# A change to a kernel

A Trainium2 kernel in raw Bass. Each change is traced through the code before it is run; then its result is given, and at the end why.

## The inputs

From the reference program:

~~~python
D_MODEL = 2048
BATCH = 1
SEQ = 256
DEPTH = 2
CHUNK = 64
N_MIXERS = 2
HEAD_DIM = 64
N_HEADS = D_MODEL // HEAD_DIM
N_KV_HEADS = N_HEADS // 8
GROUP = N_HEADS // N_KV_HEADS
WINDOW = 128
WINDOW_CHUNKS = WINDOW // CHUNK
QKV_DIM = (N_HEADS + 2 * N_KV_HEADS) * HEAD_DIM
ROPE_THETA = 10000.0
LRU_WIDTH = D_MODEL
GATE_BLOCKS = 8
GATE_BLOCK_W = LRU_WIDTH // GATE_BLOCKS
CONV_WIDTH = 4
LRU_C = 8.0
D_FF = 4 * D_MODEL
NORM_EPS = 1e-6
NEG_INF = -1e30
kernel_name = "hybrid_swa_sink_rglru_sqrelu_trunk"
_drawn_inputs = setup_inputs
def setup_inputs(seed: int = 0) -> dict:
    key = jax.random.key(seed)
    ks = iter(jax.random.split(key, 32))
    n_a = (DEPTH + N_MIXERS - 1) // N_MIXERS
    n_b = DEPTH // N_MIXERS
    f32 = jnp.float32
    def nrm(shape, fan_in):
        return jax.random.normal(next(ks), shape, f32) * (fan_in ** -0.5)
    def small(shape, s=0.01):
        return jax.random.normal(next(ks), shape, f32) * s
    x = jax.random.normal(next(ks), (BATCH, SEQ, D_MODEL), f32)
    mix_norm = 1.0 + small((DEPTH, D_MODEL), 0.05)
    mlp_norm = 1.0 + small((DEPTH, D_MODEL), 0.05)
    final_norm = 1.0 + small((D_MODEL,), 0.05)
    a_w_qkv = nrm((n_a, D_MODEL, QKV_DIM), D_MODEL)
    a_b_qkv = small((n_a, QKV_DIM))
    a_sinks = jax.random.normal(next(ks), (n_a, N_HEADS), f32) * 0.5
    a_w_o = nrm((n_a, N_HEADS * HEAD_DIM, D_MODEL), N_HEADS * HEAD_DIM)
    a_b_o = small((n_a, D_MODEL))
    b_w_in = nrm((n_b, D_MODEL, 2 * LRU_WIDTH), D_MODEL)
    b_b_in = small((n_b, 2 * LRU_WIDTH))
    b_conv_w = nrm((n_b, CONV_WIDTH, LRU_WIDTH), CONV_WIDTH)
    b_conv_b = small((n_b, LRU_WIDTH))
    b_gate_a_w = nrm((n_b, GATE_BLOCKS, GATE_BLOCK_W, GATE_BLOCK_W), GATE_BLOCK_W)
    b_gate_a_b = small((n_b, LRU_WIDTH))
    b_gate_x_w = nrm((n_b, GATE_BLOCKS, GATE_BLOCK_W, GATE_BLOCK_W), GATE_BLOCK_W)
    b_gate_x_b = small((n_b, LRU_WIDTH))
    u = jax.random.uniform(next(ks), (n_b, LRU_WIDTH), f32, 0.9, 0.999)
    base = u ** (1.0 / LRU_C)
    b_lambda = jnp.log(base) - jnp.log1p(-base)
    b_w_out = nrm((n_b, LRU_WIDTH, D_MODEL), LRU_WIDTH)
    b_b_out = small((n_b, D_MODEL))
    mlp_w_up = nrm((DEPTH, D_MODEL, D_FF), D_MODEL)
    mlp_w_down = nrm((DEPTH, D_FF, D_MODEL), D_FF)
    return {"x": x, "mix_norm": mix_norm, "mlp_norm": mlp_norm, "final_norm": final_norm,
            "a_w_qkv": a_w_qkv, "a_b_qkv": a_b_qkv, "a_sinks": a_sinks, "a_w_o": a_w_o, "a_b_o": a_b_o,
            "b_w_in": b_w_in, "b_b_in": b_b_in, "b_conv_w": b_conv_w, "b_conv_b": b_conv_b,
            "b_gate_a_w": b_gate_a_w, "b_gate_a_b": b_gate_a_b, "b_gate_x_w": b_gate_x_w,
            "b_gate_x_b": b_gate_x_b, "b_lambda": b_lambda, "b_w_out": b_w_out, "b_b_out": b_b_out,
            "mlp_w_up": mlp_w_up, "mlp_w_down": mlp_w_down}
def setup_inputs(seed=0):
    import zlib
    import numpy as np
    out = dict(_drawn_inputs(seed))
    spreads = {}
    factors = {'a_b_qkv': 3.539,
     'a_sinks': 8.0,
     'a_b_o': 3.611,
     'b_b_in': 3.978,
     'b_conv_b': 3.937,
     'b_gate_a_b': 64.0,
     'b_gate_x_b': 29.208,
     'b_b_out': 8.0}
    for name, (base, spread) in spreads.items():
        noise = np.random.default_rng([zlib.crc32(name.encode()), seed]).standard_normal(out[name].shape)
        drawn = base * np.exp(spread * noise) if base else spread * noise
        out[name] = __import__('jax').numpy.asarray(drawn.astype(out[name].dtype))
    for name, factor in factors.items():
        out[name] = (out[name] * factor).astype(out[name].dtype)
    return out
~~~

## The kernel

This version passes the check below. Parts that the changes do not touch are left out, as marked.

~~~python
from contextlib import ExitStack, contextmanager
import numpy as np
import concourse.bass as bass
from concourse import mybir
F32 = mybir.dt.float32
F32R = mybir.dt.float32r
ALU = mybir.AluOpType
ACT = mybir.ActivationFunctionType
AX_X = mybir.AxisListType.X
PART = 128
TOK = 256
D = 2048
KT = D // PART
# ... lines 14 to 22 left out
SCALE = HD ** -0.5
CH_KT = 4
PAIR_N = 256
CHUNKS = KT // CH_KT
WARM_UP = 17
SLOTS = 2 * CHUNKS
Q_QKV = (HEADS + 2 * KV_HEADS) * HD // 512
Q_WO = D // 512
Q_MLP = GROUPS * 2 * (D // 512)
# ... lines 32 to 38 left out
QUADS = QB_MLP1 + Q_MLP
PAIRS = D // PAIR_N
# ... lines 41 to 52 left out
def late_done(q):
    return q * SLOTS + 7
class Count:
    def __init__(self, sem):
        self.sem, self.fixed, self.moving = sem, 0, None
    def up(self, instruction):
        instruction.then_inc(self.sem, 1)
# ... lines 60 to 64 left out
def repeat(eng, start, stop, count=None, per_turn=0):
# ... lines 66 to 70 left out
    with eng.Fori(start, stop) as i:
        turn = (i - start) * per_turn if start else i * per_turn
        count.moving = turn if moving is None else moving + turn
# ... lines 74 to 77 left out
def build(nc, x_l, vec_d, const_d, w_qkv, w_o, w_in, ga_w, gx_w, w_out, w_up, w_down, out_l):
    rows = "(kt p) n -> p kt n"
# ... lines 80 to 85 left out
    ga_v = ga_w[0].rearrange("b (kt p) n -> p (b kt) n", p=PART)
    gx_v = gx_w[0].rearrange("b (kt p) n -> p (b kt) n", p=PART)
    ctx = ExitStack()
    with ctx:
        def sb(name, shape, dt=F32, at=ctx):
            return at.enter_context(nc.sbuf_tensor(name, shape, dt))
        def sem(name):
            return ctx.enter_context(nc.semaphore(name))
        h = sb("h", [PART, KT, TOK])
        xn = sb("xn", [PART, 2, KT, TOK], F32R)
        mid = sb("mid", [PART, 2, KT, TOK], F32R)
        w_raw = sb("w_raw", [PART, SLOTS, CH_KT, PAIR_N])
# ... lines 98 to 102 left out
        sq = sb("sq", [PART, 2, TOK])
        acc = sb("acc", [PART, 2, TOK])
        rstd = sb("rstd", [PART, TOK])
        rms = sb("rms", [PART, TOK])
        vec = sb("vec", [PART, VEC_N])
        const = sb("const", [PART, 770])
        ones = sb("ones", [PART, PART])
        eps = sb("eps", [PART, 1])
        cos, sin = const[:, 0:TOK], const[:, TOK:2 * TOK]
        swap, ident, head_rows = const[:, 512:640], const[:, 640:768], const[:, 768:770]
# ... lines 113 to 115 left out
        before = ExitStack()
        first_sq = sb("first_sq", [PART, KT, TOK], F32, before)
# ... lines 118 to 137 left out
        th = sb("th", [PART, 2, TOK])
        decay = sb("decay", [PART, 2, TOK])
        lru = sb("lru", [PART, 12, KT])
        hf = h[:, :, :].rearrange("p k t -> p (k t)")
        places = {}
        at = 0
        for name, size in (("vt", 640), ("unused", 384), ("prob", 1024), ("qa", 512), ("qb", 512), ("stat", 56),
                           ("neg_sinks", 64)):
            places[name] = hf[:, at:at + size]
            at += size
        vt, qa, qb = (places[name].rearrange("p (b t) -> p b t", b=2) for name in ("vt", "qa", "qb"))
        prob, neg_sinks = places["prob"], places["neg_sinks"]
        late_prob = hf[:, 2048:3072]
# ... lines 151 to 156 stand in the diff
        raw_loaded = [sem(f"raw_loaded{i}") for i in range(SLOTS)]
        gain_loaded, vec_loaded, const_loaded = sem("gain_loaded"), sem("vec_loaded"), sem("const_loaded")
        x_loaded = [sem(f"x_loaded{i}") for i in range(4)]
        x_again, x_again_rest = sem("x_again"), sem("x_again_rest")
        hi_ready, lo_ready, wts_used = sem("hi_ready"), sem("lo_ready"), sem("wts_used")
        half_copied, psum_free = sem("half_copied"), sem("psum_free")
        h_ready, xn_hi, xn_ready = sem("h_ready"), sem("xn_hi"), sem("xn_ready")
        sq_ready, acc_ready = sem("sq_ready"), sem("acc_ready")
        consts_set = sem("consts_set")
        stats_done, rms_ready = sem("stats_done"), sem("rms_ready")
        dve_step, act_step = sem("dve_step"), sem("act_step")
        relu_ready, squared = sem("relu_ready"), sem("squared")
        mid_hi, mid_ready = sem("mid_hi"), sem("mid_ready")
        zeros_set = sem("zeros_set")
        qkv_scaled, rope_terms = sem("qkv_scaled"), sem("rope_terms")
        rope_in, roped = sem("rope_in"), sem("roped")
        kswapped, k_hi, k_ready = sem("kswapped"), sem("k_hi"), sem("k_ready")
        vt_ready, v_transposed, v_read = sem("vt_ready"), sem("v_transposed"), sem("v_read")
        vcur_hi, vcur_ready = sem("vcur_hi"), sem("vcur_ready")
        q_hi, q_ready, scored = sem("q_hi"), sem("q_ready"), sem("scored")
        max_ready, exp_done, probs_ready = sem("max_ready"), sem("exp_done"), sem("probs_ready")
        transposed, pt_hi, pt_ready = sem("transposed"), sem("pt_hi"), sem("pt_ready")
        att_done, att_out_hi = sem("att_done"), sem("att_out_hi")
        gate_loaded, gate_hi_ready, gate_ready = sem("gate_loaded"), sem("gate_hi_ready"), sem("gate_ready")
        gates_done, y_scaled, gelu_ready = sem("gates_done"), sem("y_scaled"), sem("gelu_ready")
        sig_done, decay_in, root_done = sem("sig_done"), sem("decay_in"), sem("root_done")
        y_ready, y_sq, z_ready, y_tanh = sem("y_ready"), sem("y_sq"), sem("z_ready"), sem("y_tanh")
        x_scaled, xb_ready, tap_ready = sem("x_scaled"), sem("xb_ready"), sem("tap_ready")
        xc_ready, xc_hi, xc_lo = sem("xc_ready"), sem("xc_hi"), sem("xc_lo")
# ... lines 186 to 191 stand in the diff
            return ap.unsqueeze(1).to_broadcast([rows, 2, TOK])
        def h_pair(j):
            return h[:, bass.ds(j * 2, 2), :]
        swapped = x3.rearrange("p (b t) -> p b t", b=2)
        key_places = ((0, 0, qa), (1, 1, qa), (0, 1, swapped), (1, 0, swapped))
        def key_out(part, head, side):
            return kpad[:, part, :, side, HD:HD + TOK].rearrange("p (b s) t -> p b s t", s=2)[:, :, head, :]
        def att_place(part, j):
            return mid[:, part, bass.ds(j * 2, 2), :].rearrange("p b (c t) -> p c b t", c=4)
        def v_twice(part):
            return vcur[:, part, :, :].rearrange("p c (s d) -> p c s d", s=2)
        block = ctx.enter_context(nc.Block())
        @block.sync
        def _(sp):
            def load(q, half_i, s, view, row_tile, column):
                if not (isinstance(q, int) and q == 0):
                    sp.wait_ge(lo_ready, (q - 1) * SLOTS + half_i * CHUNKS + s + 1)
                slot = half_i * CHUNKS + s
                sp.dma_start(w_raw[:, slot, :, :],
# ... lines 211 to 217 left out
            sp.dma_start(vec[:, 0:KT], vec_d[:, 0:KT]).then_inc(gain_loaded, 16)
            for s in range(CHUNKS):
                load(0, 0, s, qkv_v, 0, HEADS * HD)
                sp.dma_start(h[:, 4 * s:4 * s + 4, :], x_l[:, 4 * s:4 * s + 4, :]).then_inc(x_loaded[s], 16)
            for s in range(CHUNKS):
                load(0, 1, s, qkv_v, 0, HEADS * HD + PAIR_N)
            sp.dma_start(vec[:, KT:VEC_N], vec_d[:, KT:VEC_N]).then_inc(vec_loaded, 16)
            sp.dma_start(const[:, :], const_d).then_inc(const_loaded, 16)
            with sp.Fori(0, Q_QKV - 1) as i:
                load_quad(i + 1, qkv_v, 0, i * 512)
            with sp.Fori(0, Q_WO) as i:
                load_quad(i + QB_WO, o_v, 0, i * 512)
            def load_mlp(base, layer):
                with sp.Fori(0, GROUPS) as g:
                    with sp.Fori(0, 4) as i:
                        load_quad(g * 8 + i + base, up_v[layer], 0, g * D + i * 512)
                    with sp.Fori(0, 4) as i:
                        load_quad(g * 8 + i + (base + 4), down_v[layer], g * KT, i * 512)
            load_mlp(QB_MLP0, 0)
            def load_lru(n):
                for s in range(CHUNKS):
                    load(n + QB_IN, 0, s, in_v, 0, n * PAIR_N + D)
                for s in range(CHUNKS):
                    load(n + QB_IN, 1, s, in_v, 0, (n * 2) * PART)
                if not isinstance(n, int):
                    sp.wait_ge(gate_ready, n)
                sp.dma_start(gate_raw[:, 0:2, :], ga_v[:, bass.ds(n * 2, 2), :]).then_inc(gate_loaded, 16)
                sp.dma_start(gate_raw[:, 2:4, :], gx_v[:, bass.ds(n * 2, 2), :]).then_inc(gate_loaded, 16)
            load_lru(0)
            with sp.Fori(1, GATE_BLOCKS) as n:
                load_lru(n)
# ... lines 249 to 257 stand in the diff
            nc.gpsimd.memset(ones[:, :], 1.0).then_inc(consts_set, 1)
            nc.gpsimd.memset(eps[:, :], EPS).then_inc(consts_set, 1)
            for buf in (kpad[:, 0], kpad[:, 1]):
                nc.gpsimd.memset(buf.bitcast(F32), 0.0).then_inc(zeros_set, 1)
            pool.wait_ge(acc_ready, PAIRS)
            nc.gpsimd.memset(qz[:, :, :, :].bitcast(F32), 0.0).then_inc(zeros_set, 1)
            pool.wait_ge(v_transposed, 1)
            pool.wait_ge(k_ready, 1)
            pool.dma_start(h[:, 0:4, :], x_l[:, 0:4, :]).then_inc(x_again, 16)
            pool.wait_ge(mid_ready, MID_MLP0)
            pool.dma_start(h[:, 4:KT, :], x_l[:, 4:KT, :]).then_inc(x_again_rest, 16)
        @block.scalar
        def _(act):
            step = Count(act_step)
            def split_hi(q, half_i, s, used=None):
                slot = half_i * CHUNKS + s
                act.wait_ge(raw_loaded[slot], (q + 1) * 16)
                if used is not None:
                    act.wait_ge(wts_used, used)
                elif not (isinstance(q, int) and q == 0 and half_i == 0):
                    act.wait_ge(wts_used, (q * 2 + half_i - 1) * CHUNKS + s + 1)
                nc.scalar.activation(w_hi[:, s, :, :], w_raw[:, slot, :, :], ACT.Copy).then_inc(hi_ready, 1)
            def next_hi(q, half_i, s):
                split_hi(q, 1, s) if half_i == 0 else split_hi(q + 1, 0, s)
            def copy_half(q, half_i, bias=None, done=None):
                act.wait_ge(wts_used, (q * 2 + half_i + 1) * CHUNKS if done is None else done)
                if not (isinstance(q, int) and q == 0 and half_i == 0):
                    act.wait_ge(psum_free, q * 2 + half_i)
                src = ps[:, 2 * half_i:2 * half_i + 2, TOK:2 * TOK]
                if bias is None:
                    nc.scalar.activation(half[:, :, :], src, ACT.Copy).then_inc(half_copied, 1)
                    return
                name, j = bias
                nc.scalar.activation(half[:, 0, :], src[:, 0, :], ACT.Identity, bias=col(name, j * 2))
                nc.scalar.activation(half[:, 1, :], src[:, 1, :], ACT.Identity,
                                     bias=col(name, j * 2 + 1)).then_inc(half_copied, 1)
            def late_hi(q):
                act.wait_ge(raw_loaded[SLOTS - 1], (q + 1) * 16)
                nc.scalar.activation(late_w[0], w_raw[:, SLOTS - 1, :, :], ACT.Copy).then_inc(hi_ready, 1)
            def after_late_hi(q, s):
                split_hi(q + 1, 0, s, q * SLOTS + CHUNKS + s)
            def norm_operand(j, ready, gain):
                act.wait_ge(h_ready, ready)
                act.wait_ge(acc_ready, ready)
                nc.scalar.activation(sq[:, :, :], h_pair(j), ACT.Square).then_inc(sq_ready, 1)
                for b in range(2):
                    last = nc.scalar.activation(xn[:, 0, bass.ds(j * 2 + b, 1), :], h[:, bass.ds(j * 2 + b, 1), :],
                                                ACT.Copy, scale=col(gain, j * 2 + b))
                last.then_inc(xn_hi, 1)
            def root(n):
                act.wait_ge(stats_done, n + 1)
                nc.scalar.activation(rms[:, :], x3[:, 0:TOK], ACT.Sqrt, bias=eps[:, :], scale=1.0 / D
                                     ).then_inc(rms_ready, 1)
            def residual(q, half_i, j, bias=None, norm=None, done=None):
                copy_half(q, half_i, bias, done)
# ... lines 313 to 315 left out
            def late_residuals(q, bias, norm):
                copy_half(q, 0, (bias, 0), late_done(q))
# ... lines 318 to 320 left out
                residual(q, 1, 1, (bias, 1), norm)
            act.wait_ge(consts_set, 2)
            nc.scalar.activation(rms[:, 0:1], eps[:, :], ACT.Sqrt)
            for s in range(CHUNKS):
# ... lines 325 to 328 left out
                for kt in range(4 * s, 4 * s + 4):
                    last = nc.scalar.activation(xn[:, 0, kt, :], h[:, kt, :], ACT.Copy, scale=col("mix0", kt))
                    if kt % 2:
                        last.then_inc(xn_hi, 1)
            def first_squares(pairs):
                for j in pairs:
                    nc.scalar.activation(first_sq[:, 2 * j:2 * j + 2, :], h_pair(j), ACT.Square
                                         ).then_inc(sq_ready, 1)
            def roped_hi(j):
# ... lines 338 to 340 left out
                nc.scalar.activation(qz[:, 0, :, :].rearrange("p b (c t) -> p b c t", c=3)[:, :, 0:3:2, :],
                                     qa[:, :, :].rearrange("p b (t c x) -> p (b t) c x", t=2, c=2),
                                     ACT.Copy).then_inc(q_hi, 1)
            def pt_split_hi(j, place=xt):
                act.wait_ge(transposed, j + 1)
                nc.scalar.activation(pt[:, 0, :, :], place, ACT.Copy).then_inc(pt_hi, 1)
            def softmax_exp(j, b, out=prob):
# ... lines 348 to 350 left out
                for m in range(4 * b, 4 * b + 4):
                    last = nc.scalar.activation(out[:, m * PART:(m + 1) * PART],
                                                xs[:, b, (m % 4) * PART:(m % 4 + 1) * PART], ACT.Exp,
                                                bias=s_neg[:, m:m + 1], scale=SCALE, accum_out=s_sum[:, m:m + 1])
# ... lines 355 to 449 left out
            def up_step(q, half_i, j, relus, norm=None):
# ... lines 451 to 456 left out
                nc.scalar.activation(mid[:, 0, bass.ds(j * 2, 2), :], u[:, :, :], ACT.Square).then_inc(mid_hi, 1)
# ... lines 458 to 480 left out
            nc.scalar.activation(lru[:, 3, :], lru[:, 2, :], ACT.Exp, scale=-1.0).then_inc(lam_exp, 1)
# ... lines 482 to 484 left out
            def gate_sigmoids(n):
                act.wait_ge(gates_done, n + 1)
                for b in range(2):
                    nc.scalar.activation(g_r[:, b, :], aux[:, 0, b * TOK:(b + 1) * TOK], ACT.Sigmoid,
                                         bias=col("ga_b", n * 2 + b))
                for b in range(2):
                    last = nc.scalar.activation(g_i[:, b, :], aux[:, 1, b * TOK:(b + 1) * TOK], ACT.Sigmoid,
                                                bias=col("gx_b", n * 2 + b))
                last.then_inc(sig_done, 1)
            def decay_tanh(n):
                act.wait_ge(sig_done, n + 1)
                for b in range(2):
                    nc.scalar.activation(th[:, b, :], g_r[:, b, :], ACT.Tanh,
                                         scale=lru[:, 1, bass.ds(n * 2 + b, 1)])
            def decay_exp(n):
                for b in range(2):
                    last = nc.scalar.activation(a_exp[:, b, :], g_r[:, b, :], ACT.Exp,
                                                scale=lru[:, 0, bass.ds(n * 2 + b, 1)])
                last.then_inc(decay_in, 1)
            def y_bias_and_square(n):
# ... lines 505 to 507 left out
                for b in range(2):
                    last = nc.scalar.activation(y[:, b, :], u[:, b, :], ACT.Identity, bias=col("b_in", n * 2 + b))
                last.then_inc(y_ready, 1)
                act.wait_ge(y_ready, n + 1)
                nc.scalar.activation(ys[:, :, :], y[:, :, :], ACT.Square, scale=0.044715 ** 0.5).then_inc(y_sq, 1)
            def y_tanh_step(n):
                act.wait_ge(z_ready, n + 1)
                nc.scalar.activation(ys[:, :, :], ys[:, :, :], ACT.Tanh, scale=0.7978845608028654).then_inc(y_tanh, 1)
            def roots(n):
                act.wait_ge(decay_in, n + 1)
                nc.scalar.activation(root_t[:, :, :], th[:, :, :], ACT.Sqrt).then_inc(root_done, 1)
            def lru_split_hi(n):
                act.wait_ge(lru_out, n + 1)
                nc.scalar.activation(mid[:, 0, bass.ds(n * 2, 2), :], v[:, :, :], ACT.Copy).then_inc(lru_hi, 1)
            def gate_split_hi(n):
# ... lines 523 to 525 left out
                nc.scalar.activation(gate_hi[:, :, :], gate_raw[:, :, :], ACT.Copy).then_inc(gate_hi_ready, 1)
            def conv_first_tap(n):
                act.wait_ge(x_scaled, n + 1)
                for b in range(2):
                    last = nc.scalar.activation(xb[:, b, TAPS - 1:], u[:, b, :], ACT.Identity,
                                                bias=col("b_in", n * 2 + (KT + b)))
                last.then_inc(xb_ready, 1)
                act.wait_ge(xb_ready, n + 1)
                for b in range(2):
                    last = nc.scalar.activation(xc[:, b, :], xb[:, b, 0:TOK], ACT.Identity,
                                                bias=col("conv_b", n * 2 + b), scale=col("conv_w", n * 2 + b))
                last.then_inc(tap_ready, 1)
            def xc_split_hi(n):
                act.wait_ge(xc_ready, n + 1)
                nc.scalar.activation(xc_split[:, 0, :, :], xc[:, :, :], ACT.Copy).then_inc(xc_hi, 1)
            def lru_quad(q, n, before, recur):
                next_hi(q, 0, 0)
# ... lines 543 to 550 left out
                next_hi(q, 0, 1)
                if before:
                    decay_exp(n - 1)
                next_hi(q, 0, 2)
                if isinstance(n, int) and n == 0:
                    root(2)
                copy_half(q, 0)
                next_hi(q, 0, 3)
                conv_first_tap(n)
                next_hi(q, 1, 0)
                if before:
                    roots(n - 1)
                next_hi(q, 1, 1)
                gate_split_hi(n)
                xc_split_hi(n)
                next_hi(q, 1, 2)
                copy_half(q, 1)
                next_hi(q, 1, 3)
# ... lines 569 to 577 left out
            next_hi(q, 0, 0)
            y_tanh_step(n)
            lru_split_hi(n - 1)
            next_hi(q, 0, 1)
            decay_exp(n)
            next_hi(q, 0, 2)
            roots(n)
            late_hi(q)
            after_late_hi(q, 0)
            lru_split_hi(n)
            after_late_hi(q, 1)
            after_late_hi(q, 2)
            late_residuals(q, "b_out", (3, "mlp1"))
            with act.Fori(1, Q_WO) as i:
# ... lines 592 to 601 stand in the diff
                nc.scalar.activation(sq[:, :, :], h_pair(j), ACT.Square).then_inc(sq_ready, 1)
                act.wait_ge(sq_ready, j + 33)
                for b in range(2):
# ... lines 605 to 619 stand in the diff
            def then(ins):
                step.up(ins)
                dve.wait_ge(dve_step, step.value)
            def split_lo(q, half_i, s):
                slot = half_i * CHUNKS + s
                dve.wait_ge(hi_ready, (q * 2 + half_i) * CHUNKS + s + 1)
                nc.vector.tensor_tensor(w_lo[:, s, :, :], w_raw[:, slot, :, :], w_hi[:, s, :, :].bitcast(F32),
                                        ALU.subtract).then_inc(lo_ready, 1)
            def late_lo(q):
                dve.wait_ge(hi_ready, (q + 1) * SLOTS)
                nc.vector.tensor_tensor(late_w[1], w_raw[:, SLOTS - 1, :, :], late_w[0].bitcast(F32), ALU.subtract
                                        ).then_inc(lo_ready, 1)
            def next_lo(q, half_i, s):
                split_lo(q, 1, s) if half_i == 0 else split_lo(q + 1, 0, s)
            def add_halves(q, half_i):
                dve.wait_ge(half_copied, q * 2 + half_i + 1)
                nc.vector.tensor_tensor(u[:, :, :], ps[:, 2 * half_i:2 * half_i + 2, 0:TOK], half[:, :, :],
                                        ALU.add).then_inc(psum_free, 1)
                dve.wait_ge(psum_free, q * 2 + half_i + 1)
            def sum_squares():
                return nc.vector.tensor_tensor(acc[:, :, :], acc[:, :, :], sq[:, :, :], ALU.add)
            def inverse_root(n):
                dve.wait_ge(rms_ready, n + 1)
                then(nc.vector.reciprocal(rstd[:, :], rms[:, :]))
                then(nc.vector.memset(acc[:, :, :], 0.0))
            def norm_operand(j, ready, gain):
                dve.wait_ge(xn_hi, ready + 8)
                for b in range(2):
                    last = nc.vector.scalar_tensor_tensor(
                        xn[:, 1, bass.ds(j * 2 + b, 1), :], in0=h[:, bass.ds(j * 2 + b, 1), :],
                        scalar=col(gain, j * 2 + b), in1=xn[:, 0, bass.ds(j * 2 + b, 1), :].bitcast(F32),
                        op0=ALU.mult, op1=ALU.subtract)
                last.then_inc(xn_ready, 1)
                dve.wait_ge(sq_ready, ready + 8)
                sum_squares().then_inc(acc_ready, 1)
            def residual(q, half_i, j, norm=None):
                add_halves(q, half_i)
                add = nc.vector.tensor_tensor(h_pair(j), h_pair(j), u[:, :, :], ALU.add)
                if norm is not None:
                    n, gain = norm
                    add.then_inc(h_ready, 1)
                    norm_operand(j, j + (8 * (n - 1) + 1), gain)
            def residual_step(q, half_i, j, norm=None):
                for s in range(3):
                    next_lo(q, half_i, s)
                residual(q, half_i, j, norm)
                next_lo(q, half_i, 3)
            def late_residuals(q, norm):
                add_halves(q, 0)
                nc.vector.tensor_tensor(h_pair(0), h_pair(0), u[:, :, :], ALU.add).then_inc(h_ready, 1)
                next_lo(q, 1, 3)
# ... lines 671 to 673 left out
            then(nc.vector.memset(acc[:, :, :], 0.0))
            dve.wait_ge(gain_loaded, 16)
            for s in range(CHUNKS):
                split_lo(0, 0, s)
                for kt in range(4 * s, 4 * s + 4):
                    if kt % 2 == 0:
                        dve.wait_ge(xn_hi, kt // 2 + 1)
                    last = nc.vector.scalar_tensor_tensor(xn[:, 1, kt, :], in0=h[:, kt, :], scalar=col("mix0", kt),
                                                          in1=xn[:, 0, kt, :].bitcast(F32),
                                                          op0=ALU.mult, op1=ALU.subtract)
                    if kt % 2:
                        last.then_inc(xn_ready, 1)
            def sum_first_squares(pairs):
                for j in pairs:
                    dve.wait_ge(sq_ready, j + 1)
                    if j:
                        dve.wait_ge(acc_ready, j)
                    nc.vector.tensor_tensor(acc[:, :, :], acc[:, :, :], first_sq[:, 2 * j:2 * j + 2, :],
                                            ALU.add).then_inc(acc_ready, 1)
            def qkv_scale(q, half_i, added=False):
                if not added:
                    add_halves(q, half_i)
                nc.vector.tensor_tensor(u[:, :, :], u[:, :, :], bc2(rstd[:, :]), ALU.mult).then_inc(qkv_scaled, 1)
            def rope(n):
                dve.wait_ge(rope_in, n + 1)
                nc.vector.tensor_tensor(qa, u[:, :, :], bc2(cos), ALU.mult).then_inc(rope_terms, 1)
                for src, dst in ((slice(HD, PART), slice(0, HD)), (slice(0, HD), slice(HD, PART))):
                    nc.vector.tensor_tensor(qb[dst], u[src, :, :], bc2(sin[src], HD), ALU.mult).then_inc(rope_terms, 1)
                dve.wait_ge(rope_terms, n * 3 + 3)
                nc.vector.tensor_tensor(qa, qa, qb, ALU.add).then_inc(roped, 1)
# ... lines 704 to 709 left out
            def softmax_max(j):
                dve.wait_ge(scored, j + 1)
                first = xs.rearrange("p b (t a c x) -> p b t a c x", t=2, a=2, c=2)
                then(nc.vector.memset(first[0:HD, :, 0, :, 0, :], NEG_BIG))
                then(nc.vector.reduce_max(s_max, xs.rearrange("p b (m k) -> p (b m) k", k=PART), AX_X))
                then(nc.vector.scalar_tensor_tensor(s_neg, in0=s_max, scalar=-SCALE,
                                                    in1=neg_sinks[:, bass.ds(j * 8, 8)], op0=ALU.mult, op1=ALU.min))
                nc.vector.tensor_tensor(s_sink, vec[:, bass.ds(VEC["sinks"] + j * 8, 8)], s_neg, ALU.add
# ... lines 718 to 747 left out
            dve.wait_ge(rms_ready, 1)
# ... lines 749 to 826 left out
            def up_step(q, half_i, j, relus, norm=None):
# ... lines 828 to 832 left out
                nc.vector.scalar_tensor_tensor(u[:, :, :], in0=u[:, :, :], scalar=0.0, in1=bc2(rstd[:, :]),
                                               op0=ALU.max, op1=ALU.mult).then_inc(relu_ready, 1)
                dve.wait_ge(relu_ready, relus + 1)
                nc.vector.tensor_tensor(v[:, :, :], u[:, :, :], u[:, :, :], ALU.mult).then_inc(squared, 1)
# ... lines 837 to 896 left out
            def recurrence(n):
                dve.wait_ge(root_done, n + 1)
                then(nc.vector.scalar_tensor_tensor(a_exp[:, :, :], in0=a_exp[:, :, :], scalar=1.0,
                                                    in1=root_t[:, :, :], op0=ALU.add, op1=ALU.mult))
                then(nc.vector.tensor_tensor(driven[:, :, :], driven[:, :, :], a_exp[:, :, :], ALU.mult))
                for b in range(2):
                    ins = nc.vector.tensor_tensor_scan(v[:, b, :], decay[:, b, :], driven[:, b, :], 0.0,
                                                       ALU.mult, ALU.add)
                ins.then_inc(scanned, 1)
            def recurrent_output(n):
                dve.wait_ge(scanned, n + 1)
                nc.vector.scalar_tensor_tensor(v[:, :, :], in0=v[:, :, :], scalar=0.5, in1=gelu[:, :, :],
                                               op0=ALU.mult, op1=ALU.mult).then_inc(lru_out, 1)
            def gelu_argument(n):
                dve.wait_ge(y_sq, n + 1)
                nc.vector.scalar_tensor_tensor(ys[:, :, :], in0=ys[:, :, :], scalar=1.0, in1=y[:, :, :],
                                               op0=ALU.add, op1=ALU.mult).then_inc(z_ready, 1)
            def gelu_product(n, outs):
# ... lines 915 to 917 left out
                nc.vector.scalar_tensor_tensor(gelu[:, :, :], in0=ys[:, :, :], scalar=1.0, in1=y[:, :, :],
                                               op0=ALU.add, op1=ALU.mult).then_inc(gelu_ready, 1)
# ... lines 920 to 928 left out
            def scaled(q, half_i):
                add_halves(q, half_i)
                return nc.vector.tensor_tensor(u[:, :, :], u[:, :, :], bc2(rstd[:, :]), ALU.mult)
            def conv(n):
                dve.wait_ge(tap_ready, n + 1)
                for tap in range(1, TAPS):
                    for b in range(2):
                        last = nc.vector.scalar_tensor_tensor(
                            xc[:, b, :], in0=xb[:, b, tap:tap + TOK], scalar=col("conv_w", n * 2 + (b + tap * KT)),
                            in1=xc[:, b, :], op0=ALU.mult, op1=ALU.add)
                    if tap < TAPS - 1:
                        then(last)
# ... lines 941 to 945 left out
            def lru_quad(q, n, before, recur):
                next_lo(q, 0, 0)
# ... lines 948 to 956 left out
                next_lo(q, 0, 1)
# ... lines 958 to 961 left out
                next_lo(q, 0, 2)
# ... lines 963 to 965 left out
                next_lo(q, 0, 3)
                conv(n)
                next_lo(q, 1, 0)
                next_lo(q, 1, 1)
                gate_split_lo(n)
                xc_split_lo(n)
                next_lo(q, 1, 2)
                scaled(q, 1).then_inc(y_scaled, 1)
                next_lo(q, 1, 3)
# ... lines 975 to 983 left out
            next_lo(q, 0, 0)
            gelu_product(n, n)
            lru_split_lo(n - 1)
            next_lo(q, 0, 1)
            decay_terms(n)
            next_lo(q, 0, 2)
            recurrence(n)
            recurrent_output(n)
            lru_split_lo(n)
            late_lo(q)
            for s in range(3):
                next_lo(q, 1, s)
            late_residuals(q, (3, "mlp1"))
            with dve.Fori(1, Q_WO) as i:
# ... lines 998 to 1023 stand in the diff
                pe.wait_ge(lo_ready, (q * 2 + half_i) * CHUNKS + s + 1)
                if s == 0 and not (isinstance(q, int) and q == 0):
                    pe.wait_ge(psum_free, q * 2 + half_i - 1)
                pe.wait_ge(ready_sem, ready + 2 * s + 2)
                hi, lo = late_w if late else (w_hi[:, s], w_lo[:, s])
                for k in range(CH_KT):
                    kt = s * CH_KT + k
                    for b in range(2):
                        nc.tensor.matmul(ps[:, 2 * half_i + b, :], hi[:, k, b * PART:(b + 1) * PART],
                                         operand[:, :, kt, :], start=kt == 0, stop=False)
                    for b in range(2):
                        last = nc.tensor.matmul(ps[:, 2 * half_i + b, TOK:2 * TOK], lo[:, k, b * PART:(b + 1) * PART],
                                                operand[:, 0, kt, :], start=False, stop=kt == KT - 1)
                last.then_inc(wts_used, 1)
# ... lines 1038 to 1049 left out
            def stats(n):
                pe.wait_ge(acc_ready, 8 * (n + 1))
                nc.tensor.matmul(x3[:, 0:TOK], ones[:, :], acc[:, 0, :], start=True, stop=False)
                nc.tensor.matmul(x3[:, 0:TOK], ones[:, :], acc[:, 1, :], start=False, stop=True
                                 ).then_inc(stats_done, 1)
            def swap_keys():
                pe.wait_ge(roped, 1)
                nc.tensor.matmul(x3, swap, qa, start=True, stop=True).then_inc(kswapped, 1)
            def transpose_v():
                pe.wait_ge(vt_ready, 1)
                for b in range(2):
                    for c in range(4):
                        last = nc.tensor.transpose(xs[:, b, c * PART:(c + 1) * PART], vt[:, b, HD * c:HD * c + PART],
                                                   ident)
                last.then_inc(v_transposed, 1)
            def scores(j, g):
# ... lines 1066 to 1071 left out
                for b in range(2):
                    for t in range(2):
                        for e in range(2):
                            q_hi_t = qz[:, 0, 2 * b + t, HD * e:HD * e + PART]
                            q_lo_t = qz[:, 1, 2 * b + t, HD * e:HD * e + PART]
                            band = slice(HD * (2 * t + e), HD * (2 * t + e) + PART)
# ... lines 1078 to 1081 left out
            def transpose_probs(j, place=xt, src=prob):
# ... lines 1083 to 1085 left out
                for b in range(2):
                    for t in range(2):
                        for a in range(2):
                            m = 4 * b + 2 * t + a
                            at = a * TOK + t * PART
                            last = nc.tensor.transpose(place[:, b, at:at + PART], src[:, m * PART:(m + 1) * PART], ident)
                last.then_inc(transposed, 1)
            def attend(j, g):
# ... lines 1094 to 1097 left out
                p_hi, p_lo = (pt[:, part, :, :].rearrange("p b (a c t) -> p c b a t", a=2, c=4) for part in range(2))
# ... lines 1099 to 1103 left out
            with pe.Fori(0, WARM_UP):
                nc.tensor.matmul(x0[:, 0:PART], ones[:, :], ones[:, :], start=True, stop=True)
# ... lines 1106 to 1129 left out
            last_j, last_g = PAIRS - 1, KV_HEADS - 1
# ... lines 1131 to 1140 left out
            def mlp(base, norm, mid_base):
# ... lines 1142 to 1147 left out
                with pe.Fori(1, GROUPS) as g:
                    with pe.Fori(0, 4) as i:
                        quad(g * 8 + i + base, *operand)
                    with pe.Fori(0, 4) as i:
                        quad(g * 8 + i + (base + 4), mid, mid_ready, g * PAIRS + mid_base)
            mlp(QB_MLP0, 1, MID_MLP0)
            def gates(n):
# ... lines 1155 to 1158 left out
                for gate in range(2):
                    for b in range(2):
                        for k in range(2):
                            cols = slice(b * PART, b * PART + PART)
                            last = three(aux[:, gate, b * TOK:(b + 1) * TOK], gate_hi[:, 2 * gate + k, cols],
                                         gate_lo[:, 2 * gate + k, cols], xc_split[:, 0, k, :], xc_split[:, 1, k, :],
                                         k == 0, k == 1)
                last.then_inc(gates_done, 1)
            lru_in = (xn, xn_ready, 16)
            quad(QB_IN, *lru_in, {3: lambda: stats(2)})
            with pe.Fori(1, GATE_BLOCKS) as n:
                quad(n + QB_IN, *lru_in, {0: lambda: gates(n - 1)})
            lru_done = (mid, mid_ready, MID_LRU)
            gates(GATE_BLOCKS - 1)
            late_quad(QB_OUT, lru_done, {})
# ... lines 1174 to 1186 stand in the diff
    ang = np.arange(TOK, dtype=np.float32)[:, None] * freqs[None, :]
    p = np.arange(PART)
    cos = np.cos(ang).astype(np.float32).T[p % half]
    sin = np.sin(ang).astype(np.float32).T[p % half] * np.where(p < HD, 1.0, -1.0)[:, None]
    swap = np.zeros((PART, PART), np.float32)
    swap[p, p ^ half] = 1.0
    head = (p // half) % 2
    rows = np.stack([head == 0, head == 1], axis=1)
    return np.concatenate([cos, sin, swap, np.eye(PART), rows], axis=1).astype(np.float32)
def _halves_apart(a):
    heads = a[..., :(HEADS + KV_HEADS) * HD]
    pairs = heads.reshape(*heads.shape[:-1], -1, 2, 2, HD // 2).swapaxes(-3, -2)
    return np.concatenate([pairs.reshape(heads.shape), a[..., heads.shape[-1]:]], axis=-1)
def _columns(a):
    return np.asarray(a).reshape(-1, PART).T
def kernel(**inputs):
    import concourse.bacc as bacc
    from concourse.bass_utils import run_bass_kernel_spmd
    a = {k: np.asarray(v) for k, v in inputs.items()}
    a["a_w_qkv"], a["a_b_qkv"] = _halves_apart(a["a_w_qkv"]), _halves_apart(a["a_b_qkv"])
    x_l = np.ascontiguousarray(a["x"][0].T.reshape(KT, PART, TOK).transpose(1, 0, 2))
    sinks = np.broadcast_to(a["a_sinks"][0].reshape(PAIRS, 2, 1, 2), (PAIRS, 2, 2, 2)).reshape(1, 64)
    parts = [a["mix_norm"][0], a["mlp_norm"][0], a["mix_norm"][1], a["mlp_norm"][1], a["final_norm"],
             a["a_b_qkv"][0], a["a_b_o"][0], a["b_b_in"][0], a["b_conv_w"][0].reshape(-1), a["b_conv_b"][0],
             a["b_gate_a_b"][0], a["b_gate_x_b"][0], a["b_lambda"][0], a["b_b_out"][0]]
    vec = np.ascontiguousarray(np.concatenate([_columns(p) for p in parts]
                                              + [np.broadcast_to(sinks, (PART, 64))], axis=1))
    arrays = {"x_l": x_l, "vec": vec, "const": _rope_tables()}
    for name in ("a_w_qkv", "a_w_o", "b_w_in", "b_gate_a_w", "b_gate_x_w", "b_w_out", "mlp_w_up", "mlp_w_down"):
        arrays[name] = np.ascontiguousarray(a[name])
    nc = bacc.Bacc("TRN2", target_bir_lowering=False, num_devices=1)
# ... lines 1218 to 1225 stand in the diff
~~~

## The check

Each version is built for the chip and then run in the instruction-level simulator with its race detector on. The run must end, and the outputs must be finite and agree with the reference within bounds. A version can fail by a data race, a semaphore race, a deadlock, NaN or inf, wrong values, a read of memory that it has not written, or a refusal by the build. The simulator fills memory that was never written with NaN and refuses most reads of bytes that still belong to an earlier tile.

## Change 1, to the kernel above

~~~diff
--- before.py
+++ after.py
@@ -151,6 +151,11 @@
         s_max, s_neg, s_sink, s_esink, s_sum, s_den, s_rden = (places["stat"][:, 8 * i:8 * i + 8] for i in range(7))
         ps = ctx.enter_context(nc.psum_tensor("ps", [PART, 4, 512], F32))
         aux = ctx.enter_context(nc.psum_tensor("aux", [PART, 4, 512], F32))
+        tail_ps = ((aux[:, 0, :], aux[:, 1, :]), (aux[:, 2, :], aux[:, 3, :]),
+                   (ps[:, 0, :], ps[:, 1, :]), (ps[:, 2, :], ps[:, 3, :]))
+        tail_stat = ps[:, 3, 384:400].rearrange("p (t x) -> p t x", t=2)
+        tail_root, tail_scale = acc[:, 0, 0:2], acc[:, 0, 2:4]
+        tail_out = w_raw[:, 0:4, :, :].rearrange("p s k n -> p (s k n)").rearrange("p (t d) -> p t d", t=2)
         x0, xs, x3 = aux[:, 0, :], aux[:, 0:2, :], aux[:, 3, :]
         xt = aux[:, 2:4, :]
         att_out = xt.rearrange("p x (c b a t) -> p (x c) b a t", c=2, b=2, a=2)
@@ -186,6 +191,9 @@
         scanned, lru_out, lru_hi = sem("scanned"), sem("lru_out"), sem("lru_hi")
         lam_abs, lam_exp = sem("lam_abs"), sem("lam_exp")
         hg_ready, final_ready, stored = sem("hg_ready"), sem("final_ready"), sem("stored")
+        tail_added, tail_turned = sem("tail_added"), sem("tail_turned")
+        tail_rms, tail_rstd = sem("tail_rms"), sem("tail_rstd")
+        act_out, dve_out = sem("act_out"), sem("dve_out")
         def col(name, i):
             return vec[:, bass.ds(VEC[name] + i, 1)]
         def bc2(ap, rows=PART):
@@ -249,9 +257,13 @@
             with sp.Fori(0, Q_WO) as i:
                 load_quad(i + QB_OUT, out_v, 0, i * 512)
             load_mlp(QB_MLP1, 1)
-            for j in range(PAIRS):
-                sp.wait_ge(final_ready, j + 1)
-                sp.dma_start(out_l[:, 2 * j:2 * j + 2, :], h[:, 2 * j:2 * j + 2, :]).then_inc(stored, 16)
+            final_v = out_l.rearrange("(t p) d -> p t d", p=PART)
+            for g in range(4):
+                cols = slice(512 * g, 512 * g + 512)
+                sp.wait_ge(act_out, g + 1)
+                sp.dma_start(final_v[:, 0, cols], tail_out[:, 0, cols]).then_inc(stored, 16)
+                sp.wait_ge(dve_out, g + 1)
+                sp.dma_start(final_v[:, 1, cols], tail_out[:, 1, cols]).then_inc(stored, 16)
             sp.wait_ge(stored, 16 * PAIRS)
         @block.gpsimd
         def _(pool):
@@ -592,10 +604,9 @@
                 residual_step(i + QB_OUT, 0, i * 2, ("b_out", i * 2), (3, "mlp1"))
                 residual_step(i + QB_OUT, 1, i * 2 + 1, ("b_out", i * 2 + 1), (3, "mlp1"))
             last = mlp(QB_MLP1, 3, "mlp1", GROUPS * PAIRS)
-            def final_step(q, half_i, j, more=True):
-                if more:
-                    for s in range(3):
-                        next_hi(q, half_i, s)
+            def final_step(q, half_i, j):
+                for s in range(3):
+                    next_hi(q, half_i, s)
                 copy_half(q, half_i)
                 act.wait_ge(h_ready, j + 25)
                 act.wait_ge(acc_ready, j + 32)
@@ -605,15 +616,23 @@
                     one = h[:, bass.ds(j * 2 + b, 1), :]
                     done = nc.scalar.activation(one, one, ACT.Copy, scale=col("fin", j * 2 + b))
                 done.then_inc(hg_ready, 1)
-                if more:
-                    next_hi(q, half_i, 3)
+                next_hi(q, half_i, 3)
             with act.Fori(0, 3) as i:
                 final_step(i + last, 0, i * 2)
                 final_step(i + last, 1, i * 2 + 1)
             final_step(last + 3, 0, 6)
             nc.scalar.activation(rms[:, 0:1], eps[:, :], ACT.Sqrt)
-            final_step(last + 3, 1, 7, False)
-            root(4)
+            act.wait_ge(h_ready, 32)
+            act.wait_ge(acc_ready, 5 * PAIRS - 1)
+            nc.scalar.activation(sq[:, :, :], h_pair(PAIRS - 1), ACT.Square).then_inc(sq_ready, 1)
+            act.wait_ge(stats_done, 5)
+            nc.scalar.activation(tail_root, tail_stat[:, :, 0], ACT.Sqrt, bias=eps[:, :], scale=1.0 / D
+                                 ).then_inc(tail_rms, 1)
+            act.wait_ge(tail_rstd, 1)
+            for g in range(4):
+                act.wait_ge(tail_turned, g + 1)
+                nc.scalar.activation(tail_out[:, 0, 512 * g:512 * g + 512], tail_ps[g][0], ACT.Copy,
+                                     scale=tail_scale[:, 0:1]).then_inc(act_out, 1)
         @block.vector
         def _(dve):
             step = Count(dve_step)
@@ -998,26 +1017,34 @@
                 residual_step(i + QB_OUT, 0, i * 2, (3, "mlp1"))
                 residual_step(i + QB_OUT, 1, i * 2 + 1, (3, "mlp1"))
             last = mlp(QB_MLP1, 3, "mlp1", GROUPS * PAIRS)
-            def final_step(q, half_i, j, more=True):
-                if more:
-                    for s in range(3):
-                        next_lo(q, half_i, s)
+            def final_step(q, half_i, j):
+                for s in range(3):
+                    next_lo(q, half_i, s)
                 add_halves(q, half_i)
                 nc.vector.tensor_tensor(h_pair(j), h_pair(j), u[:, :, :], ALU.add).then_inc(h_ready, 1)
-                if more:
-                    dve.wait_ge(sq_ready, j + 33)
-                    sum_squares().then_inc(acc_ready, 1)
-                    next_lo(q, half_i, 3)
+                dve.wait_ge(sq_ready, j + 33)
+                sum_squares().then_inc(acc_ready, 1)
+                next_lo(q, half_i, 3)
             with dve.Fori(0, 3) as i:
                 final_step(i + last, 0, i * 2)
                 final_step(i + last, 1, i * 2 + 1)
             final_step(last + 3, 0, 6)
-            final_step(last + 3, 1, 7, False)
-            dve.wait_ge(rms_ready, 5)
-            then(nc.vector.reciprocal(rstd[:, :], rms[:, :]))
-            dve.wait_ge(hg_ready, PAIRS)
-            for j in range(PAIRS):
-                nc.vector.tensor_tensor(h_pair(j), h_pair(j), bc2(rstd[:, :]), ALU.mult).then_inc(final_ready, 1)
+            end = PAIRS - 1
+            dve.wait_ge(wts_used, QUADS * SLOTS)
+            nc.vector.tensor_tensor(h_pair(end), h_pair(end), ps[:, 2:4, 0:TOK], ALU.add).then_inc(tail_added, 1)
+            dve.wait_ge(tail_added, 1)
+            nc.vector.tensor_tensor(h_pair(end), h_pair(end), ps[:, 2:4, TOK:2 * TOK], ALU.add).then_inc(h_ready, 1)
+            dve.wait_ge(h_ready, 32)
+            for b in range(2):
+                done = nc.vector.tensor_scalar(u[:, b, :], h[:, 2 * end + b, :], col("fin", 2 * end + b), None, ALU.mult)
+            done.then_inc(final_ready, 1)
+            dve.wait_ge(tail_rms, 1)
+            nc.vector.reciprocal(tail_scale, tail_root).then_inc(tail_rstd, 1)
+            dve.wait_ge(tail_rstd, 1)
+            for g in range(4):
+                dve.wait_ge(tail_turned, g + 1)
+                nc.vector.tensor_scalar(tail_out[:, 1, 512 * g:512 * g + 512], tail_ps[g][1], tail_scale[:, 1:2], None,
+                                        ALU.mult).then_inc(dve_out, 1)
         @block.tensor
         def _(pe):
             def products(q, half_i, s, operand, ready_sem, ready, late=False):
@@ -1174,13 +1201,32 @@
             with pe.Fori(1, Q_WO) as i:
                 quad(i + QB_OUT, *lru_done)
             mlp(QB_MLP1, 3, MID_MLP1)
-            pe.wait_ge(acc_ready, 5 * PAIRS - 1)
-            for b in range(2):
-                nc.tensor.matmul(x3[:, 0:TOK], ones[:, :], acc[:, b, :], start=b == 0, stop=False)
+            def turn(kt, source):
+                for t in range(2):
+                    at = kt % 4 * PART
+                    last = nc.tensor.transpose(tail_ps[kt // 4][t][:, at:at + PART], source[:, t * PART:(t + 1) * PART],
+                                               ident)
+                return last
+            pe.wait_ge(hg_ready, PAIRS - 1)
+            for g in range(3):
+                if g == 2:
+                    pe.wait_ge(psum_free, 2 * QUADS - 1)
+                for kt in range(4 * g, 4 * g + 4):
+                    last = turn(kt, h[:, kt, :])
+                last.then_inc(tail_turned, 1)
             pe.wait_ge(sq_ready, 5 * PAIRS)
-            for b in range(2):
-                last = nc.tensor.matmul(x3[:, 0:TOK], ones[:, :], sq[:, b, :], start=False, stop=b == 1)
+            for t in range(2):
+                tok = slice(t * PART, (t + 1) * PART)
+                for n, part in enumerate((acc[:, 0, tok], acc[:, 1, tok], sq[:, 0, tok], sq[:, 1, tok])):
+                    last = nc.tensor.matmul(tail_stat[:, t, :], part, ones[:, 0:8], start=n == 0, stop=n == 3)
             last.then_inc(stats_done, 1)
+            for kt in (12, 13):
+                turn(kt, h[:, kt, :])
+            pe.wait_ge(final_ready, 1)
+            pe.wait_ge(tail_rms, 1)
+            for kt in (14, 15):
+                last = turn(kt, u[:, kt - 14, :])
+            last.then_inc(tail_turned, 1)
 def _rope_tables():
     half = HD // 2
     freqs = (np.float32(10000.0) ** (-np.arange(half, dtype=np.float32) / np.float32(half))).astype(np.float32)
@@ -1218,8 +1264,7 @@
     arrays = {f"{n}_dram": v for n, v in arrays.items()}
     args = [nc.dram_tensor(n, v.shape, mybir.dt.from_np(v.dtype), kind="ExternalInput").ap()
             for n, v in arrays.items()]
-    out = nc.dram_tensor("out_l", (PART, KT, TOK), F32, kind="ExternalOutput").ap()
+    out = nc.dram_tensor("out_l", (TOK, D), F32, kind="ExternalOutput").ap()
     build(nc, *args, out)
     r = run_bass_kernel_spmd(nc, [arrays], core_ids=[0])
-    y = r.results[0]["out_l"]
-    return np.ascontiguousarray(y.transpose(1, 0, 2).reshape(D, TOK).T).reshape(1, TOK, D)
+    return r.results[0]["out_l"].reshape(1, TOK, D)
~~~

### Trace

1. Hunks in order.
- Aliases: `tail_ps` (aux banks 0–3, ps banks 0–3), `tail_stat` = ps bank 3 columns 384:400, `tail_root`/`tail_scale` = `acc[:, 0, 0:2]`/`[2:4]`, `tail_out` = `w_raw` slots 0–3 as [128, 2, 2048].
- Semaphores `tail_added`, `tail_turned`, `tail_rms`, `tail_rstd`, `act_out`, `dve_out`.
- SP: eight stores from `tail_out`, gated by `act_out`/`dve_out`.
- ACT: `final_step` loses `more`; pair 7 is written inline without `copy_half` or gain; new root; four scaled copies from PSUM.
- DVE: pair 7 adds both PSUM halves into `h`, gain goes into `u`; reciprocal; four scaled copies.
- PE: transposes of `h` and `u` into `tail_ps`; the statistics matmul swaps its operands.
- Host: output becomes (TOK, D).

2. Counts. Let q = QUADS−1. `hg_ready` comes from `final_step` j = 0..6, so it ends at 7 = `PAIRS - 1`, which PE waits for. `h_ready` is j+25, so 31 after j=6 and 32 after the inline add. `acc_ready` reaches 39 at j=6, matching `5 * PAIRS - 1`. `sq_ready` is 39 at j=6 and 40 inline. `stats_done` 5 is the value `root(4)` waited for. `tail_turned`, `act_out` and `dve_out` each end at 4; `stored` ends at 8×16 = `16 * PAIRS`. The removed `copy_half(q, 1)` takes the last `half_copied` with it and the removed `add_halves` the last `psum_free`. `psum_free` then ends at 2q+1 = `2 * QUADS - 1`, exactly PE's wait. All waits are reachable.

3. Is there a cycle? PE finishes `mlp`, turns g = 0..2, then waits on `sq_ready` 40. That needs ACT past `h_ready` 32, which needs DVE past `wts_used` = `QUADS * SLOTS` from PE's earlier matmuls. Then come `stats_done` 5, `tail_rms`, `tail_rstd`, and `final_ready` from DVE before its `tail_rms` wait. The chain runs forward only.

4. Do transposes g = 0, 1 overwrite aux while it is still read? The last readers of aux banks 0, 1 and 3 are `root(3)` on `x3` and the gate sigmoids, all ACT instructions that precede the `hg_ready` increments, with `rms_ready` and `sig_done` attached; bank 2 was last read through `att_out` by ACT and DVE, and PE has long since waited for the `mid_ready` that follows those reads. `h` kt 0..13 is read after `hg_ready` 7, attached to the gain write. Closed by `pe.wait_ge(hg_ready, PAIRS - 1)`.

5. g = 2 writes ps banks 0, 1, the accumulators of half 0. `add_halves(q, 0)` raises `psum_free` to 2q+1, and it had waited for `half_copied`, so ACT's read of those banks is covered as well. The wait `pe.wait_ge(psum_free, 2 * QUADS - 1)` closes it.

6. ps banks 2, 3 hold half 1 of the last quad and are read by DVE's two adds, each with one PSUM input, which is legal. PE next writes bank 3 (`tail_stat`) after `sq_ready` 40. ACT's Square waited for `h_ready` 32, attached to the second add, and the first add is fenced by `tail_added`. Both reads are complete before the statistics and before kt 12, 13. Did the first add need an order against earlier writes of `h_pair(7)`? The previous MLP group's residual write precedes many later DVE increments that PE consumed before `wts_used` reached its last value; those lines are partly left out.

7. Statistics. `part` is [128 features, 128 tokens] as stationary operand, `ones[:, 0:8]` moving, output [128 tokens, 8]. Group t=0 writes columns 384:392 and ends; group t=1 then starts on 392:400. The Trainium skill, "PSUM — Partial Sum Buffer", states that a first matmul clears written-bits over the bank and not the data, so the finished t=0 sums stay readable. `acc` holds pairs 0..6, `sq` pair 7, both squared before the gain. PE reads `acc` after `sq_ready` 40, whose ACT instruction followed `act.wait_ge(acc_ready, 39)`; the dropped PE wait on `acc_ready` is replaced through that chain. The sums are right.

8. `tail_root` overwrites `acc[:, 0, 0:2]` after `act.wait_ge(stats_done, 5)`, so PE has read `acc`. DVE writes `tail_scale` after `tail_rms`; both ACT and DVE wait for `tail_rstd` before using it as a pointer scalar. These accesses are ordered.

9. Bank 3 between the statistics and the last turn. PE order after `last.then_inc(stats_done, 1)`:
`for kt in (12, 13): turn(kt, h[:, kt, :])`, and only afterwards `pe.wait_ge(final_ready, 1)`, `pe.wait_ge(tail_rms, 1)`.
For kt=12: `kt // 4` = 3, `at` = 0; t=0 writes ps bank 2 columns 0:128, t=1 writes `tail_ps[3][1]` = ps bank 3 columns 0:128. For kt=13, `at` = 128, t=1 writes bank 3 columns 128:256. All 128 partitions.
ACT meanwhile: `act.wait_ge(stats_done, 5)`, then the Sqrt reads `tail_stat[:, :, 0]`, bank 3 columns 384 and 392, all 128 partitions.
Is this read ordered against the two transposes into bank 3? ACT waits only on `stats_done`, which fires before them and says nothing of their completion. PE waits on `tail_rms` only before kt 14, 15; that wait protects kt=15, whose `at` = 384 overwrites the statistic bytes themselves. For kt 12, 13 no semaphore lies between PE's write and ACT's read in either direction. The columns are disjoint, but the same skill page states that two engines on one bank and quadrant collide even on disjoint columns, and gives the rule to guard by bank. The four transposes issue directly behind the matmul that releases ACT, so the overlap is also likely in time. This is an unordered TensorE write and ScalarE read on ps bank 3.

10. Output copies. ACT reads `tail_ps[g][0]`, DVE `tail_ps[g][1]`: different banks for every g (aux 0/1, aux 2/3, ps 0/1, ps 2/3). Each waits on `tail_turned` g+1. While g = 0..2 are read, PE writes only ps banks 2, 3. DVE's read of bank 3 follows `tail_rms`. No collision among these.

11. `u` reuse. DVE writes `u` after `h_ready` 32, a DVE increment later than the add of j=6 that read `u`; PE reads it after `final_ready`. Gain columns 14, 15 match kt 14, 15. Closed by those two waits.

12. `tail_out` in `w_raw` slots 0–3: 4×4×256 = 4096 = 2×2048 elements. The last loads and `split_hi`/`split_lo` reads of these slots belong to (q, 0), consumed by PE through `lo_ready` before `tail_turned`. Token t·128+p maps to row `(t p)`, and column 512g + (kt%4)·128 + feature equals kt·128 + feature. Each of the eight stores reads a region written just before. The layout agrees with the reshape on the host. The transposes are fp32 SBUF to PSUM with `ident`, a legal pairing; `const_loaded` was met long before.

13. Weighing. Counts, cycle, values and layout all close. The one open pair is step 9: the kt 12, 13 transposes into ps bank 3 against ACT's read of `tail_stat`, unordered on every schedule at bank level, though on separate columns. The Trainium skill does not say how the simulator's detector treats disjoint columns of a bank, which leaves some room for a pass. The forecast is a PSUM bank conflict reported as a data race.

Verdict before the run: it fails with a data race (chance of passing: 30 in 100).

### Result

The version failed with a data race.

~~~text
PsumBankConflict: PSUM bank conflict (core 0): Activation READ(ps) and the earlier PE WRITE(ps) both use PSUM bank 3, partitions 0-31, and nothing orders them: the earlier instruction is PE instruction #11494 and engine Activation is only synchronized with PE instructions through #11490.
Prior Instruction I-10088 :  PE Matmult out=[dt.float32@ps_set+1664:[[2048, 128], [1, 128]]] in=[dt.float32@const_set+640:[[770, 128], [1, 128]], dt.float32@h_set+3456:[[4096, 128], [1, 128]]] start_tensor_calc=True stop_tensor_calc=True is_transpose=True tile_size=(128, 128) tile_position=(0, 0) 
Current Instruction I-3494 : ACT Activation wait:S[stats_done]>=5 out=[dt.float32@acc_set:[[512, 128], [1, 2]]] in=[dt.float32@ps_set+1920:[[2048, 128], [8, 2]], dt.float32@eps_set:[[1, 128], [1, 1]], 0.00048828125, 0] func=ActivationFunctionType.Sqrt  update:S[tail_rms]++1
~~~

## Trying a fix

Step 9 found it. Offset 1664 is 3*512 + 128, the kt 13, t = 1 transpose, PE #11494; offset 1920 is `tail_stat`, read by ACT behind `stats_done` 5, which reaches only #11490. PE must wait for `tail_rms` before kt 12.

~~~diff
--- before.py
+++ after.py
@@ -1221,8 +1221,8 @@
                     last = nc.tensor.matmul(tail_stat[:, t, :], part, ones[:, 0:8], start=n == 0, stop=n == 3)
             last.then_inc(stats_done, 1)
+            pe.wait_ge(tail_rms, 1)
             for kt in (12, 13):
                 turn(kt, h[:, kt, :])
             pe.wait_ge(final_ready, 1)
-            pe.wait_ge(tail_rms, 1)
             for kt in (14, 15):
                 last = turn(kt, u[:, kt - 14, :])
~~~

`tail_rms` is attached to the Sqrt that reads `tail_stat`, so all later turns into ps bank 3 now follow that read. ACT needs only `stats_done` 5, already issued by PE, so no cycle arises, and no count changes. DVE's bank 3 adds precede `h_ready` 32. The output copies use separate banks or follow `tail_turned`. The remaining risk is a later fault in the new stores or values that the first error hid. Chance of passing: 90 in 100.

The patched version passed the check.

The run confirms that PE's wait on `tail_rms` closes the reported pair and that no further fault shows in the check; the patched version was not run on a chip. The patch cures the fault. "PE must wait for `tail_rms` before kt 12" is too wide: the t = 0 turns write ps bank 2, so only the bank 3 turns need it. Given up is the possible overlap of the t = 0 turns of kt 12 and 13 with the Sqrt; the t = 1 turns were never free to overlap it.

## Why change 1 failed

The rule comes from the Trainium skill, "PSUM — Partial Sum Buffer": two engines must be kept apart per bank and quadrant, even on disjoint columns. Before the change, `root(4)` read `x3` after PE's last matmul, so no later PE write could overlap that read.

By that page, an overlap on a chip raises `PSUM_COLLISION` (status 1004) and can corrupt the statistics that are read.

The trace in hindsight. Step 9 decided it and holds: it named the kt 12 and 13 transposes into ps bank 3 against the Sqrt's read. The result settles the doubt of step 13: the detector objects although the columns are disjoint. Step 4 (the last readers of aux) and the end of step 6 (earlier writes of `h_pair(7)`) rested on left-out lines; the patched version keeps those accesses unchanged and passed, so the simulator accepts them. The trace named no second fault, and none showed.

To carry over. When a change packs a small result into spare columns of a PSUM bank that TensorE goes on writing, check that every later TensorE write to that bank, in a quadrant that the other engine's read touches, is ordered against that read, in either direction, including the writes to other columns.
